# A change to a kernel

A Trainium2 kernel in raw Bass for eight cores. Each change is traced through the code before it is run; then its result is given, and at the end why.

## The inputs

From the reference program:

~~~python
D_MODEL = 1024
BATCH = 8
SEQ = 4096
DEPTH = 2
D_CONV = D_MODEL
CONV_WIDTH = 3
RET_HEADS = 4
RET_QK_DIM = 128
RET_V_DIM = 256
RET_QK = RET_HEADS * RET_QK_DIM
RET_V = RET_HEADS * RET_V_DIM
CHUNK = 128
ROPE_BASE = 10000.0
D_FF = 4 * D_MODEL
EPS = 1e-6
MAX_START = 1024
IN_SIZES = (D_CONV, D_CONV, D_CONV, RET_QK, RET_QK, RET_V, RET_V, D_MODEL, D_MODEL)
D_IN = 3 * D_CONV + 2 * RET_QK + 2 * RET_V + 2 * D_MODEL
def setup_inputs(seed: int = 0) -> dict:
    key = jax.random.key(seed)
    ks = jax.random.split(key, 14)
    f32 = jnp.float32
    def dense(k, fan_in, fan_out):
        return jax.random.normal(k, (DEPTH, fan_in, fan_out), f32) * (fan_in ** -0.5)
    def gain(k, shape):
        return 1.0 + 0.02 * jax.random.normal(k, shape, f32)
    x = jax.random.normal(ks[0], (BATCH, SEQ, D_MODEL), f32)
    start = jax.random.randint(ks[1], (BATCH, 1), 0, MAX_START, dtype=jnp.int32)
    positions = (start + jnp.arange(SEQ, dtype=jnp.int32)[None, :]).astype(jnp.int32)
    return {
        "x": x,
        "positions": positions,
        "norm_mix": gain(ks[2], (DEPTH, D_MODEL)),
        "w_in": dense(ks[3], D_MODEL, D_IN),
        "conv_w": jax.random.normal(ks[4], (DEPTH, CONV_WIDTH, D_CONV), f32) * (CONV_WIDTH ** -0.5),
        "w_conv_out": dense(ks[5], D_CONV, D_MODEL),
        "ret_norm": gain(ks[6], (DEPTH, RET_V)),
        "w_ret_out": dense(ks[7], RET_V, D_MODEL),
        "w_o": dense(ks[8], D_MODEL, D_MODEL),
        "norm_mlp": gain(ks[9], (DEPTH, D_MODEL)),
        "w_up": dense(ks[10], D_MODEL, D_FF),
        "w_down": dense(ks[11], D_FF, D_MODEL),
        "norm_final": gain(ks[12], (D_MODEL,)),
    }
~~~

## The kernel

This version passes the check below. Parts that the changes do not touch are left out, as marked.

~~~python
import numpy as np
from collections import deque
from contextlib import ExitStack
import concourse.bass as bass
import concourse.mybir as mybir
from concourse.bass_utils import run_bass_kernel_spmd
F32 = mybir.dt.float32
BF16 = mybir.dt.bfloat16
I32 = mybir.dt.int32
AF = mybir.ActivationFunctionType
ALU = mybir.AluOpType
PI = float(np.pi)
P = 128
T = 512
G = 4
D = 1024
L = 2
H = 4
EPS = 1e-6
NB = 4
NBLK = 38
CAST_AHEAD = 10
N_CAST_SEM = 12
O_CB, O_CC, O_CU, O_Q, O_K, O_V, O_G, O_GA, O_GB = 0, 1024, 2048, 3072, 3584, 4096, 5120, 6144, 7168
C_ID = 0
C_MASK = 128
C_DQ = 640
C_DK = 656
C_INVF = 672
C_MH = 736
NCONST = 740
GC4 = [float((1.0 - 2.0 ** (-5.0 - h)) ** 512.0) for h in range(4)]
PL = 48
P_NF = L * PL
NPAR = P_NF + 1024
B_CONVA, B_Q, B_K, B_V, B_CONVB, B_G, B_E, B_WO, B_MLP = 0, 3, 4, 5, 7, 10, 12, 20, 22
def layer_blocks():
    blocks = []
    chunks = []
    for c in range(8):
        chunks += [("w_in", 0, O_CC + c * 128, 128), ("w_in", 0, O_CU + c * 128, 128), ("w_in", 0, O_CB + c * 128, 128)]
    for j in range(3):
        blocks.append(chunks[4 * j:4 * j + 4])
    for off in (O_Q, O_K, O_V, O_V + 512):
        blocks.append([("w_in", 0, off, 512)])
    for j in range(3, 6):
        blocks.append(chunks[4 * j:4 * j + 4])
    for off in (O_G, O_G + 512):
        blocks.append([("w_in", 0, off, 512)])
    for c in range(8):
        blocks.append([("w_conv_out", 0, c * 128, 128), ("w_ret_out", 0, c * 128, 128),
                       ("w_in", 0, O_GA + c * 128, 128), ("w_in", 0, O_GB + c * 128, 128)])
    for cb in range(2):
        blocks.append([("w_o", 0, cb * 512, 512)])
    for hf in range(2):
        for j in range(4):
            blocks.append([("w_up", 0, (hf * 4 + j) * 512, 512)])
        for cb in range(2):
            for kg in range(2):
                blocks.append([("w_down", (hf * 16 + kg * 8) * 128, cb * 512, 512)])
    assert len(blocks) == NBLK
    return blocks
def conv_block(c, kind):
    n = 3 * (c % 4) + kind
    return (B_CONVA if c < 4 else B_CONVB) + n // 4, n % 4
class Count:
    def __init__(self, sem):
        self.sem = sem
        self.n = 0
        self.at = {}
    def mark(self, event, by=1):
        self.n += by
        self.at[event] = self.n
class Banks:
    def __init__(self):
        self.order = deque(range(8))
        self.turns = [0] * 8
        self.at = {}
    def take(self, group):
        b = self.order.popleft()
        t = self.turns[b]
        self.turns[b] += 1
        self.at[group] = (b, t)
        return b, t
    def put(self, b):
        self.order.append(b)
def pass_steps(it, l, ntiles):
    p = it * L + l
    s = []
# ... lines 90 to 94 left out
    if l == 0 and it + 1 < ntiles:
        s.append(("load_x", it + 1))
    s += [("q", p, g) for g in range(G)]
    s += [("k", p, g) for g in range(G)]
    s += [("v", p, vb, g) for vb in range(2) for g in range(G)]
    s += [("conv", p, c) for c in range(4, 8)]
    if l == L - 1 and it + 1 < ntiles:
        s.append(("pos", it + 1))
    fill = [("gp", p, gb, g) for gb in range(2) for g in range(G)]
    fill += [(k, p, c) for c in range(3) for k in ("ga", "yc", "gb")]
    order = ("A0 A1 f f B0 D0 U0 B1 C0 A2 f f D1 U1 B2 N0 C1 A3 f f D2 U2 B3 M0 N1 C2 f f "
             "D3 M1 N2 E0 C3 f f M2 N3 E1 U3 f f M3 E2 f f f f E3 f")
    for w in order.split():
        if w == "f":
            s.append(fill.pop(0))
        else:
            s.append(("ret" + w[0], p, int(w[1])))
    s += fill
    for c in range(8):
        if c >= 3:
            s += [("ga", p, c), ("yc", p, c), ("gb", p, c)]
        s.append(("yr", p, c))
    wo = [("wo", p, cb, g) for cb in range(2) for g in range(G)]
    raw = [("raw", p, g) for g in range(G)]
    tr2 = [("tr2", p, g) for g in range(G)]
    s += wo[:5] + [raw[0], wo[5], raw[1], tr2[0], wo[6], raw[2], tr2[1], wo[7], raw[3], tr2[2], tr2[3]]
    s.append(("stats2", p))
    for hf in range(2):
        s += [("up", p, hf, j) for j in range(16)]
# ... lines 124 to 138 left out
def build(ntiles=8):
    S_TOK = ntiles * T
    NP = ntiles * L
    nc = bass.Bass("TRN2", target_bir_lowering=False)
    x_d = nc.dram_tensor("x", [S_TOK, D], F32, kind="ExternalInput").ap()
    pos_d = nc.dram_tensor("pos", [1, S_TOK], I32, kind="ExternalInput").ap()
    cst_d = nc.dram_tensor("cst", [P, NCONST], F32, kind="ExternalInput").ap()
    par_d = nc.dram_tensor("par", [P, NPAR], F32, kind="ExternalInput").ap()
    wd = {
        "w_in": nc.dram_tensor("w_in", [L, D, 8192], F32, kind="ExternalInput").ap(),
        "w_conv_out": nc.dram_tensor("w_conv_out", [L, D, D], F32, kind="ExternalInput").ap(),
        "w_ret_out": nc.dram_tensor("w_ret_out", [L, D, D], F32, kind="ExternalInput").ap(),
        "w_o": nc.dram_tensor("w_o", [L, D, D], F32, kind="ExternalInput").ap(),
        "w_up": nc.dram_tensor("w_up", [L, D, 4096], F32, kind="ExternalInput").ap(),
        "w_down": nc.dram_tensor("w_down", [L, 4096, D], F32, kind="ExternalInput").ap(),
    }
    out_d = nc.dram_tensor("out", [S_TOK, D], F32, kind="ExternalOutput").ap()
    wbf_d = nc.dram_tensor("wbf", [L * NBLK * P, 4096], BF16).ap()
    LB = layer_blocks()
    NBF = L * NBLK
    NSTREAM = ntiles * L * NBLK
    steps = [s for it in range(ntiles) for l in range(L) for s in pass_steps(it, l, ntiles)]
    with ExitStack() as st:
        def sb(name, shape, dt):
            return st.enter_context(nc.sbuf_tensor("sb_" + name, shape, dt))
        def sem(name):
            return st.enter_context(nc.semaphore(name))
# ... lines 166 to 168 left out
        fm = sb("fm", [P, 32, T], BF16)
        x_sbs = [sb("x_sb%d" % i, [P, G, D], F32) for i in range(2)]
        xs_bf = [sb("xs%d" % i, [P, D], BF16) for i in range(2)]
        wring = [sb("wr%d" % i, [P, 4096], BF16) for i in range(NB)]
        scr = [sb("scr%d" % i, [P, T], F32) for i in range(6)]
        zbuf = [sb("zb%d" % i, [P, T + 2], F32) for i in range(2)]
# ... lines 175 to 195 left out
        rstd = sb("rstd", [P, G], F32)
        ssq2 = sb("ssq2", [P, G], F32)
        rstd2 = sb("rstd2", [P, G], F32)
        ps = [st.enter_context(nc.psum_tensor("bk%d" % i, [P, 512], F32)) for i in range(8)]
        maskT = cst[:, C_MASK:C_MASK + 512]
        mhalf = cst[:, C_MH:C_MH + 1]
        bank_full = [sem("bank_full%d" % i) for i in range(8)]
        bank_free = [sem("bank_free%d" % i) for i in range(8)]
        banks = Banks()
        bank = banks.at
        const_in = Count(sem("const_in"))
        param_in = Count(sem("param_in"))
        x_in = Count(sem("x_in"))
        pos_in = Count(sem("pos_in"))
        slot_full = [Count(sem("slot_full%d" % i)) for i in range(NB)]
        cast_done = [Count(sem("cast_done%d" % i)) for i in range(N_CAST_SEM)]
        out_done = [Count(sem("out_done%d" % i)) for i in range(2)]
        setup_done = Count(sem("setup_done"))
        ssq_done = Count(sem("ssq_done"))
        ms_done = Count(sem("ms_done"))
        rstd_done = Count(sem("rstd_done"))
        xs_done = Count(sem("xs_done"))
        ssq2_done = Count(sem("ssq2_done"))
        rstd2_done = Count(sem("rstd2_done"))
        posf_done = Count(sem("posf_done"))
        ang_step = Count(sem("ang_step"))
        trig_done = Count(sem("trig_done"))
        tab_done = Count(sem("tab_done"))
# ... lines 224 to 234 left out
        gn_done = Count(sem("gn_done"))
        nrm_done = Count(sem("nrm_done"))
        gated_done = Count(sem("gated_done"))
        merged_done = Count(sem("merged_done"))
        relu_done = Count(sem("relu_done"))
        sqp_done = Count(sem("sqp_done"))
        sqv_done = Count(sem("sqv_done"))
        fin_act = Count(sem("fin_act"))
        fin_dve = Count(sem("fin_dve"))
        def evac(eng, group):
            b, t = bank[group]
            return bank_free[b], t + 1
        last_use = {}
        def tensor_program():
            pe = nc.tensor
            fresh = set()
            def weights(i):
                slot = i % NB
                if i not in fresh:
                    fresh.add(i)
                    pe.wait_ge(slot_full[slot].sem, slot_full[slot].at[i])
                return wring[slot]
            def by_feature(group, w, quarter, src, halves=None):
                b, t = banks.take(group)
                if t:
                    pe.wait_ge(bank_free[b], t)
                for kc in range(8):
                    if halves is not None and kc % 4 == 0:
                        pe.wait_ge(*halves[kc // 4])
                    ins = pe.matmul(ps[b][:, :], lhsT=w[:, kc * 512 + quarter * P: kc * 512 + (quarter + 1) * P],
                                    rhs=fm[:, src + kc, :], start=(kc == 0), stop=(kc == 7))
                ins.then_inc(bank_full[b], 1)
                banks.put(b)
            def by_token(group, ws, src, g, halves=None):
                b, t = banks.take(group)
                if t:
                    pe.wait_ge(bank_free[b], t)
                n = 8 * len(ws)
                for i in range(n):
                    if halves is not None and i % (n // 2) == 0:
                        for h in halves[i // (n // 2)]:
                            pe.wait_ge(*h)
                    ins = pe.matmul(ps[b][:, :], lhsT=fm[:, src + i, g * P:(g + 1) * P],
                                    rhs=ws[i // 8][:, (i % 8) * 512:(i % 8 + 1) * 512], start=(i == 0), stop=(i == n - 1))
                ins.then_inc(bank_full[b], 1)
                banks.put(b)
            def to_features(group, src, half):
                b, t = banks.take(group)
                if t:
                    pe.wait_ge(bank_free[b], t)
                tp = ps[b][:].bitcast(BF16)
                for j in range(4):
                    c = half * 4 + j
                    ins = pe.transpose(out=tp[:, j * P:(j + 1) * P], in_=src[:, c * P:(c + 1) * P], identity=ident[:])
                ins.then_inc(bank_full[b], 1)
                banks.put(b)
            state_banks = [None, None]
            for s in steps:
# ... lines 293 to 303 left out
                elif kind in ("tr", "tr2"):
                    p, g = s[1:]
                    if p == 0 and g == 0 and kind == "tr":
                        pe.wait_ge(setup_done.sem, setup_done.at["ident"])
                    pe.wait_ge(xs_done.sem, xs_done.at[("raw" if kind == "tr2" else "pre", p, g)])
                    for half in range(2):
                        to_features((kind, p, g, half), xs_bf[g % 2], half)
                elif kind == "conv":
                    p, c = s[1:]
                    for k3 in range(3):
                        blk, quarter = conv_block(c, k3)
                        w = weights(p * NBLK + blk)
                        need = [evac(pe, ("tr", p, 3, 0)), evac(pe, ("tr", p, 3, 1))] if c == 0 and k3 == 0 else None
                        by_feature((("cc", "cu", "cb")[k3], p, c), w, quarter, 0, need)
# ... lines 318 to 361 left out
                elif kind == "retD":
                    p, g = s[1:]
                    for hp in range(2):
# ... lines 365 to 370 left out
                        for hh in range(2):
                            h = hp * 2 + hh
                            first = (g == 0 and hh == 0)
                            ins = pe.matmul(ps[b][:, hh * 256:(hh + 1) * 256], lhsT=kr[:, g, h * P:(h + 1) * P],
                                            rhs=v_bf[:, g, h * 256:(h + 1) * 256], start=first, stop=True,
                                            skip_group_check=(not first))
                        if g < G - 1:
                            ins.then_inc(qk_mm.sem, 1)
                            qk_mm.mark((p, g, hp))
                        else:
                            ins.then_inc(bank_full[b], 1)
                elif kind == "retC":
# ... lines 383 to 407 left out
                        banks.put(b)
                elif kind == "retU":
                    if s[2] == G - 1:
                        for hp in range(2):
                            banks.put(state_banks[hp][0])
                elif kind == "retE":
                    p, g = s[1:]
                    pe.wait_ge(gated_done.sem, gated_done.at[(p, g)])
                    for half in range(2):
                        to_features(("retE", p, g, half), gated[g % 2], half)
                elif kind in ("ga", "gb", "yc", "yr"):
                    p, c = s[1:]
                    w = weights(p * NBLK + B_E + c)
                    if kind == "yc":
                        if c == 0:
                            pe.wait_ge(*evac(pe, ("cb", p, 7)))
                        by_feature(s, w, 0, 8)
                    elif kind == "yr":
                        if c == 0:
                            pe.wait_ge(*evac(pe, ("retE", p, G - 1, 0)))
                            pe.wait_ge(*evac(pe, ("retE", p, G - 1, 1)))
                        by_feature(s, w, 1, 16)
                        last_use[p * NBLK + B_E + c] = s
                    else:
                        by_feature(s, w, 2 if kind == "ga" else 3, 0)
                elif kind == "wo":
                    p, cb, g = s[1:]
                    i = p * NBLK + B_WO + cb
                    w = weights(i)
                    need = None
                    if cb == 0 and g == 0:
                        need = [[(merged_done.sem, merged_done.at[(p, 3)])], [(merged_done.sem, merged_done.at[(p, 7)])]]
                    by_token(s, [w], 24, g, need)
                    last_use[i] = s
                elif kind == "up":
                    p, hf, j = s[1:]
                    i = p * NBLK + B_MLP + hf * 8 + j // 4
                    need = None
                    if hf == 0 and j == 0:
                        need = [evac(pe, ("tr2", p, 3, 0)), evac(pe, ("tr2", p, 3, 1))]
                    by_feature(s, weights(i), j % 4, 0, need)
                    last_use[i] = s
                elif kind == "down":
                    p, hf, cb, g = s[1:]
                    i = p * NBLK + B_MLP + hf * 8 + 4 + cb * 2
                    ws = [weights(i), weights(i + 1)]
                    need = None
                    if cb == 0 and g == 0:
                        need = [[(sqp_done.sem, sqp_done.at[(p, hf, 6)]), (sqv_done.sem, sqv_done.at[(p, hf, 7)])],
                                [(sqp_done.sem, sqp_done.at[(p, hf, 14)]), (sqv_done.sem, sqv_done.at[(p, hf, 15)])]]
                    by_token(s, ws, 8, g, need)
                    last_use[i] = last_use[i + 1] = s
                yield
        def scalar_program():
            act = nc.scalar
            for s in steps:
# ... lines 464 to 468 left out
                    angr = scr[1][:, :].rearrange("p (t n) -> p t n", t=2)
                    act.activation(out=sinb[:].rearrange("p g i -> p (g i)"), in_=angr[:, 0, :], func=AF.Sin).then_inc(
                        trig_done.sem, 1)
                    trig_done.mark((s[1], "sin"))
                    act.activation(out=cosb[:].rearrange("p g i -> p (g i)"), in_=angr[:, 1, :], func=AF.Sin).then_inc(
                        trig_done.sem, 1)
                    trig_done.mark((s[1], "cos"))
                elif kind in ("pre", "final"):
                    if kind == "pre":
                        p, g = s[1:]
                        it = p // L
                        if p % L == 0:
                            act.wait_ge(x_in.sem, x_in.at[it])
                        else:
                            act.wait_ge(*evac(act, ("down", p - 1, 1, 1, g)))
                    else:
                        it, g = s[1:]
                        act.wait_ge(*evac(act, ("down", it * L + L - 1, 1, 1, g)))
                    x_sb = x_sbs[it % 2]
                    if kind == "pre" and g >= 2:
                        b, t = bank[("tr", p, g - 2, 1)]
                        act.wait_ge(bank_full[b], t + 1)
                    elif kind == "pre" and p > 0:
                        b, t = bank[("tr2", p - 1, g + 2, 1)]
                        act.wait_ge(bank_full[b], t + 1)
# ... lines 494 to 503 left out
                    if kind == "pre":
                        act.activation(out=xs_bf[g % 2][:], in_=x_sb[:, g, :], func=AF.Copy, scale=rstd[:, g:g + 1]).then_inc(
                            xs_done.sem, 1)
                        xs_done.mark(s)
                    else:
                        k = out_done[g % 2]
                        if k.n:
                            act.wait_ge(k.sem, k.n)
# ... lines 512 to 514 left out
                elif kind == "raw":
                    p, g = s[1:]
                    act.wait_ge(*evac(act, ("wo", p, 1, g)))
                    if g >= 2:
                        b, t = bank[("tr2", p, g - 2, 1)]
                    else:
                        b, t = bank[("tr", p, g + 2, 1)]
                    act.wait_ge(bank_full[b], t + 1)
                    act.activation(out=xs_bf[g % 2][:], in_=x_sbs[p // L % 2][:, g, :], func=AF.Copy).then_inc(xs_done.sem, 1)
                    xs_done.mark(s)
                elif kind == "stats2":
                    p = s[1]
                    for g in range(G):
                        b, t = bank[("retE", p, 2 + g % 2, 1)]
                        act.wait_ge(bank_full[b], t + 1)
                        if g >= 2:
                            act.wait_ge(ssq2_done.sem, ssq2_done.at[(p, g - 2)])
                        act.activation(out=gated[g % 2][:], in_=x_sbs[p // L % 2][:, g, :], func=AF.Square,
                                       accum_out=ssq2[:, g:g + 1]).then_inc(ssq2_done.sem, 1)
                        ssq2_done.mark((p, g))
# ... lines 535 to 598 left out
                elif kind in ("ga", "gb"):
# ... lines 600 to 604 left out
                    elif c == 2:
                        act.wait_ge(*evac(act, ("gp", p, 1, 2 if kind == "ga" else 3)))
                    i = 2 * (c % 3) + (kind == "gb")
                    act.activation(out=scr[i][:], in_=ps[b][:, :], func=AF.Sigmoid).then_inc(bank_free[b], 1)
# ... lines 609 to 618 left out
                yield
        def vector_program():
            dve = nc.vector
            for l in range(L):
# ... lines 623 to 633 left out
            for s in steps:
# ... lines 635 to 643 left out
                elif kind == "tables":
# ... lines 645 to 683 left out
                    dve.wait_ge(ang_step.sem, ang_step.at[(it, "cos")])
                    dve.tensor_scalar(out=angr, in0=angr, scalar1=-PI, scalar2=PI, op0=ALU.max, op1=ALU.min).then_inc(ang_step.sem, 1)
                    ang_step.mark((it, "clamped"))
                    yield
# ... lines 688 to 826 left out
                elif kind == "retM":
# ... lines 828 to 835 left out
                    nrm_done.mark((p, g))
                elif kind in ("yc", "yr"):
                    p, c = s[1:]
                    i = 2 * (c % 3) + (kind == "yr")
                    b, t = bank[s]
                    dve.wait_ge(bank_full[b], t + 1)
                    dve.wait_ge(*evac(dve, ("ga" if kind == "yc" else "gb", p, c)))
                    dve.tensor_tensor(out=scr[i][:], in0=ps[b][:, :], in1=scr[i][:], op=ALU.mult).then_inc(bank_free[b], 1)
                elif kind == "wo":
                    p, cb, g = s[1:]
                    x_sb = x_sbs[p // L % 2]
                    b, t = bank[s]
                    dve.wait_ge(bank_full[b], t + 1)
# ... lines 849 to 857 left out
                elif kind == "down":
                    p, hf, cb, g = s[1:]
                    x_sb = x_sbs[p // L % 2]
                    b, t = bank[s]
                    dve.wait_ge(bank_full[b], t + 1)
                    if hf == 0 and cb == 0 and g == 0:
                        dve.wait_ge(rstd2_done.sem, rstd2_done.at[(p, "inv")])
                    if hf == 1 and g == 0 and cb == 0:
                        dve.wait_ge(*evac(dve, ("down", p, 0, 1, G - 1)))
                    dve.scalar_tensor_tensor(out=x_sb[:, g, cb * 512:(cb + 1) * 512], in0=ps[b][:, :], scalar=rstd2[:, g:g + 1],
                                             in1=x_sb[:, g, cb * 512:(cb + 1) * 512], op0=ALU.mult, op1=ALU.add).then_inc(bank_free[b], 1)
                yield
        def gpsimd_program():
            pool = nc.gpsimd
            cast = [0]
            def casts_up_to(n):
                while cast[0] <= min(n, NBF - 1):
                    sid = cast[0]
                    l, j = divmod(sid, NBLK)
                    done = cast_done[sid % N_CAST_SEM]
                    if done.n:
                        pool.wait_ge(done.sem, done.n)
                    off = 0
                    for (name, row0, col0, ncols) in LB[j]:
                        src = wd[name][l, row0:row0 + 8 * P, col0:col0 + ncols].rearrange("(kc p) c -> p kc c", p=P)
                        dst = wbf_d[sid * P:(sid + 1) * P, :].rearrange("p (kc c) -> p kc c", kc=8)[:, :, off:off + ncols]
                        pool.dma_start(out=dst, in_=src).then_inc(done.sem, 16)
                        done.mark(sid, 16)
                        off += ncols
                    cast[0] += 1
            casts_up_to(NB - 1 + CAST_AHEAD)
            yield
            for n, s in enumerate(steps):
                kind = s[0]
                for i in released.get(n, ()):
                    if i + NB < NBF:
                        casts_up_to(i + NB + CAST_AHEAD)
                if kind in ("pre", "final"):
                    g = s[2]
                    pool.wait_ge(ms_done.sem, ms_done.at[s])
                    pool.tensor_tensor(out=rstd[:, g:g + 1], in0=rstd[:, g:g + 1], in1=mhalf, op=ALU.pow).then_inc(rstd_done.sem, 1)
                    rstd_done.mark(s)
                elif kind == "conv":
                    p, c = s[1:]
                    if p == 0 and c == 0:
                        pool.wait_ge(setup_done.sem, setup_done.at["halo"])
                    z = zbuf[c % 2]
                    if p * 8 + c >= 2:
                        pp, cc = divmod(p * 8 + c - 2, 8)
                        pool.wait_ge(tap_done.sem, tap_done.at[(pp, cc, 0)])
                    if p >= L:
                        pool.wait_ge(halo_out.sem, (p - L) * 8 + c + 1)
                    pool.tensor_copy(out=z[:, 0:2], in_=halo[:, p % L, c, :]).then_inc(halo_in.sem, 1)
                    pool.wait_ge(*evac(pool, ("cu", p, c)))
                    pool.wait_ge(halo_in.sem, p * 8 + c + 1)
                    pool.tensor_copy(out=halo[:, p % L, c, :], in_=z[:, T:T + 2]).then_inc(halo_out.sem, 1)
                elif kind in ("q", "k"):
                    p, g = s[1:]
                    i = g % 2 * 2
                    pa = scr[i][:, :].rearrange("p (t h i) -> p t h i", t=2, h=H)
                    pb = scr[i + 1][:, :].rearrange("p (t h i) -> p t h i", t=2, h=H)
                    out4 = (qr if kind == "q" else kr)[:, g, :].rearrange("p (h t i) -> p h t i", h=H, t=2)
                    pool.wait_ge(*evac(pool, s))
                    pool.tensor_tensor(out=out4[:, :, 0, :], in0=pa[:, 0], in1=pb[:, 0], op=ALU.subtract)
                    pool.tensor_tensor(out=out4[:, :, 1, :], in0=pa[:, 1], in1=pb[:, 1], op=ALU.add).then_inc(rot_done.sem, 1)
                    rot_done.mark(s)
                elif kind == "retN":
                    p, g = s[1:]
                    pool.wait_ge(bn_step.sem, bn_step.at[(p, g, "var")])
                    pool.tensor_tensor(out=gn_r[g % 2][:], in0=gn_r[g % 2][:], in1=cst[:, C_MH:C_MH + 4], op=ALU.pow).then_inc(
                        gn_done.sem, 1)
                    gn_done.mark((p, g))
                elif kind == "retM":
                    p, g = s[1:]
                    pool.wait_ge(nrm_done.sem, nrm_done.at[(p, g)])
                    pool.wait_ge(*evac(pool, ("gp", p, 1, g)))
                    if g >= 2:
                        b, t = bank[("retE", p, g - 2, 1)]
                        pool.wait_ge(bank_full[b], t + 1)
                    elif p > 0:
                        pool.wait_ge(ssq2_done.sem, ssq2_done.at[(p - 1, G - 1)])
                    pool.tensor_tensor(out=gated[g % 2][:], in0=on32[g % 2][:], in1=gg_bf[:, g, :], op=ALU.mult).then_inc(
                        gated_done.sem, 1)
                    gated_done.mark((p, g))
                elif kind == "yr":
                    p, c = s[1:]
                    pool.wait_ge(*evac(pool, ("yc", p, c)))
                    pool.wait_ge(*evac(pool, ("yr", p, c)))
                    i = 2 * (c % 3)
                    pool.tensor_tensor(out=fm[:, 24 + c, :], in0=scr[i][:], in1=scr[i + 1][:], op=ALU.add).then_inc(merged_done.sem, 1)
                    merged_done.mark((p, c))
                elif kind == "up":
                    p, hf, j = s[1:]
                    if j % 2 == 0:
                        pool.wait_ge(*evac(pool, s))
                        pool.tensor_tensor(out=fm[:, 8 + j, :], in0=scr[j % 6][:], in1=scr[j % 6][:], op=ALU.mult).then_inc(
                            sqp_done.sem, 1)
                        sqp_done.mark((p, hf, j))
                yield
        def sync_program():
            sp = nc.sync
            def load(i):
                slot = slot_full[i % NB]
                sid = i % NBF
                done = cast_done[sid % N_CAST_SEM]
                sp.wait_ge(done.sem, done.at[sid])
                if i >= NB:
                    b, t = bank[last_use[i - NB]]
                    sp.wait_ge(bank_full[b], t + 1)
                    sp.wait_ge(slot.sem, slot.at[i - NB])
                sp.dma_start(out=wring[i % NB][:], in_=wbf_d[sid * P:(sid + 1) * P, :]).then_inc(slot.sem, 16)
                slot.mark(i, 16)
            def load_x(it):
                if it >= 2:
                    sp.wait_ge(fin_act.sem, fin_act.at[("final", it - 2, G - 1)])
                for g in range(G):
                    sp.dma_start(out=x_sbs[it % 2][:, g, :], in_=x_d[it * T + g * P:it * T + (g + 1) * P, :]).then_inc(x_in.sem, 16)
                x_in.mark(it, 16 * G)
            sp.dma_start(out=cst[:], in_=cst_d).then_inc(const_in.sem, 16)
            const_in.mark(0, 16)
            sp.dma_start(out=par[:], in_=par_d).then_inc(param_in.sem, 16)
            param_in.mark(0, 16)
            yield
            for i in range(NB):
                load(i)
            load_x(0)
            yield
            for n, s in enumerate(steps):
                kind = s[0]
                if kind == "load_x":
                    load_x(s[1])
                elif kind == "pos":
                    it = s[1]
                    if it > 0:
                        sp.wait_ge(posf_done.sem, posf_done.at[it - 1])
                    sp.dma_start(out=posi[:], in_=pos_d[:, it * T:(it + 1) * T]).then_inc(pos_in.sem, 16)
                    pos_in.mark(it, 16)
                elif kind == "final":
                    it, g = s[1:]
                    done = out_done[g % 2]
                    r0 = it * T + g * P
                    sp.wait_ge(fin_dve.sem, fin_dve.at[s])
                    sp.dma_start(out=out_d[r0:r0 + P, :], in_=on32[g % 2][:]).then_inc(done.sem, 16)
                    done.mark(s, 16)
                for i in released.get(n, ()):
                    if i + NB < NSTREAM:
                        load(i + NB)
                yield
            for done in out_done + cast_done + slot_full:
                sp.wait_ge(done.sem, done.n)
        released = {}
        for n, s in enumerate(steps):
            if s[0] == "conv":
                p, c = s[1:]
                for k3 in range(3):
                    blk, quarter = conv_block(c, k3)
                    if quarter == 3:
                        released.setdefault(n, []).append(p * NBLK + blk)
            elif s[0] in ("q", "k") and s[2] == G - 1:
                released[n] = [s[1] * NBLK + (B_Q if s[0] == "q" else B_K)]
            elif s[0] in ("v", "gp") and s[3] == G - 1:
                released[n] = [s[1] * NBLK + (B_V if s[0] == "v" else B_G) + s[2]]
            elif s[0] == "yr":
                released[n] = [s[1] * NBLK + B_E + s[2]]
            elif s[0] == "wo" and s[3] == G - 1:
                released[n] = [s[1] * NBLK + B_WO + s[2]]
            elif s[0] == "up" and s[3] % 4 == 3:
                released[n] = [s[1] * NBLK + B_MLP + s[2] * 8 + s[3] // 4]
            elif s[0] == "down" and s[4] == G - 1:
                i = s[1] * NBLK + B_MLP + s[2] * 8 + 4 + s[3] * 2
                released[n] = [i, i + 1]
        tensor, scalar, vector, gpsimd, sync = (tensor_program(), scalar_program(), vector_program(), gpsimd_program(),
                                                sync_program())
        next(sync)
        next(vector)
        next(gpsimd)
        next(sync)
        for s in steps:
# ... lines 1036 to 1056 left out
            elif s[0] == "retU" and s[2] == G - 1:
# ... lines 1058 to 1063 left out
                next(sync)
            else:
                next(tensor)
                next(scalar)
# ... lines 1068 to 1070 left out
        next(sync, None)
    return nc
def make_consts():
    c = np.zeros((P, NCONST), np.float64)
    c[:, C_ID:C_ID + 128] = np.eye(128)
# ... lines 1076 to 1086 left out
    return c.astype(np.float32)
def make_params(norm_mix, conv_w, ret_norm, norm_mlp, norm_final):
    p = np.zeros((P, NPAR), np.float32)
    for l in range(L):
        o = l * PL
        p[:, o + 0:o + 8] = np.asarray(norm_mix[l]).reshape(8, P).T
        p[:, o + 8:o + 16] = np.asarray(ret_norm[l]).reshape(8, P).T
        p[:, o + 16:o + 24] = np.asarray(norm_mlp[l]).reshape(8, P).T
        p[:, o + 24:o + 48] = np.asarray(conv_w[l]).reshape(3, 8, P).transpose(2, 1, 0).reshape(P, 24)
    p[:, P_NF:P_NF + D] = np.asarray(norm_final)[None, :]
    return p
_NC_CACHE = {}
def kernel(x, positions, norm_mix, w_in, conv_w, w_conv_out, ret_norm, w_ret_out, w_o, norm_mlp, w_up, w_down, norm_final):
    x = np.asarray(x, np.float32)
    B, S_, _ = x.shape
# ... lines 1102 to 1124 left out
~~~

## The check

Each version is built for the chip and then run in the instruction-level simulator with its race detector on. The run must end, and the outputs must be finite and agree with the reference within bounds. A version can fail by a data race, a semaphore race, a deadlock, NaN or inf, wrong values, a read of memory that it has not written, or a refusal by the build. The simulator fills memory that was never written with NaN and refuses most reads of bytes that still belong to an earlier tile.

## Change 1, to the kernel above

~~~diff
--- before.py
+++ after.py
@@ -19,8 +19,7 @@
 EPS = 1e-6
 NB = 4
 NBLK = 38
-CAST_AHEAD = 10
-N_CAST_SEM = 12
+KEEP_AT_ONCE = 2
 O_CB, O_CC, O_CU, O_Q, O_K, O_V, O_G, O_GA, O_GB = 0, 1024, 2048, 3072, 3584, 4096, 5120, 6144, 7168
 C_ID = 0
 C_MASK = 128
@@ -36,20 +35,20 @@
 B_CONVA, B_Q, B_K, B_V, B_CONVB, B_G, B_E, B_WO, B_MLP = 0, 3, 4, 5, 7, 10, 12, 20, 22
 def layer_blocks():
     blocks = []
-    chunks = []
-    for c in range(8):
-        chunks += [("w_in", 0, O_CC + c * 128, 128), ("w_in", 0, O_CU + c * 128, 128), ("w_in", 0, O_CB + c * 128, 128)]
-    for j in range(3):
-        blocks.append(chunks[4 * j:4 * j + 4])
-    for off in (O_Q, O_K, O_V, O_V + 512):
-        blocks.append([("w_in", 0, off, 512)])
-    for j in range(3, 6):
-        blocks.append(chunks[4 * j:4 * j + 4])
+    for half in range(2):
+        pieces = []
+        for pair in range(2):
+            for off in (O_CC, O_CU, O_CB):
+                pieces.append(("w_in", 0, off + (half * 2 + pair) * 256, 256))
+        blocks += [[pieces[2 * j], pieces[2 * j + 1]] for j in range(3)]
+        if half == 0:
+            for off in (O_Q, O_K, O_V, O_V + 512):
+                blocks.append([("w_in", 0, off, 512)])
     for off in (O_G, O_G + 512):
         blocks.append([("w_in", 0, off, 512)])
-    for c in range(8):
-        blocks.append([("w_conv_out", 0, c * 128, 128), ("w_ret_out", 0, c * 128, 128),
-                       ("w_in", 0, O_GA + c * 128, 128), ("w_in", 0, O_GB + c * 128, 128)])
+    for pair in range(4):
+        blocks.append([("w_conv_out", 0, pair * 256, 256), ("w_ret_out", 0, pair * 256, 256)])
+        blocks.append([("w_in", 0, O_GA + pair * 256, 256), ("w_in", 0, O_GB + pair * 256, 256)])
     for cb in range(2):
         blocks.append([("w_o", 0, cb * 512, 512)])
     for hf in range(2):
@@ -61,8 +60,11 @@
     assert len(blocks) == NBLK
     return blocks
 def conv_block(c, kind):
-    n = 3 * (c % 4) + kind
-    return (B_CONVA if c < 4 else B_CONVB) + n // 4, n % 4
+    n = 3 * (c % 4 // 2) + kind
+    return (B_CONVA if c < 4 else B_CONVB) + n // 2, n % 2 * 2 + c % 2
+def merge_block(c, kind):
+    n = ("yc", "yr", "ga", "gb").index(kind)
+    return B_E + c // 2 * 2 + n // 2, n % 2 * 2 + c % 2
 class Count:
     def __init__(self, sem):
         self.sem = sem
@@ -205,10 +207,11 @@
         bank = banks.at
         const_in = Count(sem("const_in"))
         param_in = Count(sem("param_in"))
-        x_in = Count(sem("x_in"))
+        x_in = [Count(sem("x_in%d" % i)) for i in range(2)]
         pos_in = Count(sem("pos_in"))
         slot_full = [Count(sem("slot_full%d" % i)) for i in range(NB)]
-        cast_done = [Count(sem("cast_done%d" % i)) for i in range(N_CAST_SEM)]
+        slot_cast = [Count(sem("slot_cast%d" % i)) for i in range(NB)]
+        slot_kept = [Count(sem("slot_kept%d" % i)) for i in range(NB)]
         out_done = [Count(sem("out_done%d" % i)) for i in range(2)]
         setup_done = Count(sem("setup_done"))
         ssq_done = Count(sem("ssq_done"))
@@ -244,16 +247,18 @@
         def evac(eng, group):
             b, t = bank[group]
             return bank_free[b], t + 1
+        def landed(i):
+            k = slot_cast[i % NB] if i in slot_cast[i % NB].at else slot_full[i % NB]
+            return k.sem, k.at[i]
         last_use = {}
         def tensor_program():
             pe = nc.tensor
             fresh = set()
             def weights(i):
-                slot = i % NB
                 if i not in fresh:
                     fresh.add(i)
-                    pe.wait_ge(slot_full[slot].sem, slot_full[slot].at[i])
-                return wring[slot]
+                    pe.wait_ge(*landed(i))
+                return wring[i % NB]
             def by_feature(group, w, quarter, src, halves=None):
                 b, t = banks.take(group)
                 if t:
@@ -417,19 +422,20 @@
                         to_features(("retE", p, g, half), gated[g % 2], half)
                 elif kind in ("ga", "gb", "yc", "yr"):
                     p, c = s[1:]
-                    w = weights(p * NBLK + B_E + c)
+                    blk, quarter = merge_block(c, kind)
+                    w = weights(p * NBLK + blk)
+                    last_use[p * NBLK + blk] = s
                     if kind == "yc":
                         if c == 0:
                             pe.wait_ge(*evac(pe, ("cb", p, 7)))
-                        by_feature(s, w, 0, 8)
+                        by_feature(s, w, quarter, 8)
                     elif kind == "yr":
                         if c == 0:
                             pe.wait_ge(*evac(pe, ("retE", p, G - 1, 0)))
                             pe.wait_ge(*evac(pe, ("retE", p, G - 1, 1)))
-                        by_feature(s, w, 1, 16)
-                        last_use[p * NBLK + B_E + c] = s
+                        by_feature(s, w, quarter, 16)
                     else:
-                        by_feature(s, w, 2 if kind == "ga" else 3, 0)
+                        by_feature(s, w, quarter, 0)
                 elif kind == "wo":
                     p, cb, g = s[1:]
                     i = p * NBLK + B_WO + cb
@@ -478,7 +484,7 @@
                         p, g = s[1:]
                         it = p // L
                         if p % L == 0:
-                            act.wait_ge(x_in.sem, x_in.at[it])
+                            act.wait_ge(x_in[it % 2].sem, x_in[it % 2].at[it])
                         else:
                             act.wait_ge(*evac(act, ("down", p - 1, 1, 1, g)))
                     else:
@@ -869,29 +875,31 @@
                 yield
         def gpsimd_program():
             pool = nc.gpsimd
-            cast = [0]
-            def casts_up_to(n):
-                while cast[0] <= min(n, NBF - 1):
-                    sid = cast[0]
-                    l, j = divmod(sid, NBLK)
-                    done = cast_done[sid % N_CAST_SEM]
-                    if done.n:
-                        pool.wait_ge(done.sem, done.n)
-                    off = 0
-                    for (name, row0, col0, ncols) in LB[j]:
-                        src = wd[name][l, row0:row0 + 8 * P, col0:col0 + ncols].rearrange("(kc p) c -> p kc c", p=P)
-                        dst = wbf_d[sid * P:(sid + 1) * P, :].rearrange("p (kc c) -> p kc c", kc=8)[:, :, off:off + ncols]
-                        pool.dma_start(out=dst, in_=src).then_inc(done.sem, 16)
-                        done.mark(sid, 16)
-                        off += ncols
-                    cast[0] += 1
-            casts_up_to(NB - 1 + CAST_AHEAD)
+            def load_cast(i):
+                slot = slot_cast[i % NB]
+                kept = slot_kept[i % NB]
+                if i >= NB:
+                    b, t = bank[last_use[i - NB]]
+                    pool.wait_ge(bank_full[b], t + 1)
+                    pool.wait_ge(*landed(i - NB))
+                if i - NB in kept.at:
+                    pool.wait_ge(kept.sem, kept.at[i - NB])
+                l, j = divmod(i % NBF, NBLK)
+                off = 0
+                for (name, row0, col0, ncols) in LB[j]:
+                    src = wd[name][l, row0:row0 + 8 * P, col0:col0 + ncols].rearrange("(kc p) c -> p kc c", p=P)
+                    dst = wring[i % NB][:].rearrange("p (kc c) -> p kc c", kc=8)[:, :, off:off + ncols]
+                    pool.dma_start(out=dst, in_=src).then_inc(slot.sem, 16)
+                    slot.mark(i, 16)
+                    off += ncols
+            for i in range(NB):
+                load_cast(i)
             yield
             for n, s in enumerate(steps):
                 kind = s[0]
                 for i in released.get(n, ()):
-                    if i + NB < NBF:
-                        casts_up_to(i + NB + CAST_AHEAD)
+                    if cast_now(i + NB):
+                        load_cast(i + NB)
                 if kind in ("pre", "final"):
                     g = s[2]
                     pool.wait_ge(ms_done.sem, ms_done.at[s])
@@ -959,28 +967,38 @@
             def load(i):
                 slot = slot_full[i % NB]
                 sid = i % NBF
-                done = cast_done[sid % N_CAST_SEM]
-                sp.wait_ge(done.sem, done.at[sid])
-                if i >= NB:
-                    b, t = bank[last_use[i - NB]]
-                    sp.wait_ge(bank_full[b], t + 1)
-                    sp.wait_ge(slot.sem, slot.at[i - NB])
+                first = sid if kept_in(sid) == 0 else sid + NBF
+                kept = slot_kept[first % NB]
+                sp.wait_ge(kept.sem, kept.at[first])
+                b, t = bank[last_use[i - NB]]
+                sp.wait_ge(bank_full[b], t + 1)
+                sp.wait_ge(*landed(i - NB))
                 sp.dma_start(out=wring[i % NB][:], in_=wbf_d[sid * P:(sid + 1) * P, :]).then_inc(slot.sem, 16)
                 slot.mark(i, 16)
+            def keep(i):
+                kept = slot_kept[i % NB]
+                sid = i % NBF
+                sp.wait_ge(*landed(i))
+                if kept.n:
+                    sp.wait_ge(kept.sem, kept.n)
+                sp.dma_start(out=wbf_d[sid * P:(sid + 1) * P, :], in_=wring[i % NB][:]).then_inc(kept.sem, 16)
+                kept.mark(i, 16)
             def load_x(it):
                 if it >= 2:
                     sp.wait_ge(fin_act.sem, fin_act.at[("final", it - 2, G - 1)])
                 for g in range(G):
-                    sp.dma_start(out=x_sbs[it % 2][:, g, :], in_=x_d[it * T + g * P:it * T + (g + 1) * P, :]).then_inc(x_in.sem, 16)
-                x_in.mark(it, 16 * G)
+                    sp.dma_start(out=x_sbs[it % 2][:, g, :], in_=x_d[it * T + g * P:it * T + (g + 1) * P, :]).then_inc(
+                        x_in[it % 2].sem, 16)
+                x_in[it % 2].mark(it, 16 * G)
             sp.dma_start(out=cst[:], in_=cst_d).then_inc(const_in.sem, 16)
             const_in.mark(0, 16)
             sp.dma_start(out=par[:], in_=par_d).then_inc(param_in.sem, 16)
             param_in.mark(0, 16)
             yield
+            load_x(0)
             for i in range(NB):
-                load(i)
-            load_x(0)
+                if kept_in(i) == 0:
+                    keep(i)
             yield
             for n, s in enumerate(steps):
                 kind = s[0]
@@ -1000,25 +1018,35 @@
                     sp.dma_start(out=out_d[r0:r0 + P, :], in_=on32[g % 2][:]).then_inc(done.sem, 16)
                     done.mark(s, 16)
                 for i in released.get(n, ()):
-                    if i + NB < NSTREAM:
+                    if cast_now(i + NB):
+                        if kept_in((i + NB) % NBF) == (i + NB) // NBF:
+                            keep(i + NB)
+                    elif i + NB < NSTREAM:
                         load(i + NB)
                 yield
-            for done in out_done + cast_done + slot_full:
+            for done in out_done + slot_kept + slot_cast + slot_full:
                 sp.wait_ge(done.sem, done.n)
+        def kept_in(sid):
+            return 0 if sid % KEEP_AT_ONCE == 0 else 1
+        def cast_now(i):
+            return i // NBF <= kept_in(i % NBF) and i < NSTREAM
         released = {}
         for n, s in enumerate(steps):
             if s[0] == "conv":
                 p, c = s[1:]
-                for k3 in range(3):
-                    blk, quarter = conv_block(c, k3)
-                    if quarter == 3:
-                        released.setdefault(n, []).append(p * NBLK + blk)
+                blk = p * NBLK + (B_CONVA if c < 4 else B_CONVB)
+                if c % 4 == 1:
+                    released[n] = [blk]
+                elif c % 4 == 3:
+                    released[n] = [blk + 1, blk + 2]
             elif s[0] in ("q", "k") and s[2] == G - 1:
                 released[n] = [s[1] * NBLK + (B_Q if s[0] == "q" else B_K)]
             elif s[0] in ("v", "gp") and s[3] == G - 1:
                 released[n] = [s[1] * NBLK + (B_V if s[0] == "v" else B_G) + s[2]]
             elif s[0] == "yr":
-                released[n] = [s[1] * NBLK + B_E + s[2]]
+                if s[2] % 2 == 1:
+                    i = s[1] * NBLK + B_E + s[2] - 1
+                    released[n] = [i, i + 1]
             elif s[0] == "wo" and s[3] == G - 1:
                 released[n] = [s[1] * NBLK + B_WO + s[2]]
             elif s[0] == "up" and s[3] % 4 == 3:
~~~

### Trace

1. The diff, in order.
- Constants: `CAST_AHEAD` and `N_CAST_SEM` go; `KEEP_AT_ONCE = 2` comes.
- `layer_blocks`, `conv_block`, `merge_block`: conv and merge blocks hold two pieces of 256 columns.
- Semaphores: `x_in` is split in two; `cast_done` gives way to `slot_cast` and `slot_kept`, four each.
- `landed(i)`: picks the semaphore that filled a slot; used by `weights`.
- Merge matmuls: block and quarter come from `merge_block`; `last_use` is set at every use.
- Scalar: waits on the split `x_in`.
- Gpsimd: `load_cast` casts straight into `wring`.
- Sync: `load` is rewritten; `keep` copies `wring` to `wbf_d`.
- `released`, `cast_now`, `kept_in` and the final waits change.

2. Do the blocks still number 38? 3 conv, 4 q/k/v, 3 conv, 2 gate, 8 merge, 2 wo and 16 MLP make 38. `NBF` is 76. Pieces per half are CC0, CU0, CB0, CC1, CU1, CB1. For c=2, kind 0: n=3, block 1, quarter 2, so column 256 of the block, where CC1 begins. For c=7, kind 2: n=5, block B_CONVB+2, quarter 3, the last 128 columns. For `gb`, c=5: n=3, block B_E+5, quarter 3, the second half of O_GB pair 2. Indices match the data.

3. Are slots released too early? Conv block 0 ends with cu at c=1; block 1 holds CB0 and CC1 and ends at c=3; block 2 ends at c=3. The new list releases at c%4==1 and 3, which agrees. Where `last_use` is set for conv is left out (kernel). Merge blocks 12 and 13 are released at `yr` c=1. The fill steps already use c=2, thus blocks 14 and 15: four live blocks in four slots. Blocks 16 and 17, needed at c=4, are queued at `yr` c=1, before it. This fits.

4. Can Pool's new waits close a cycle? At step n, Pool waits for PE's group of a released block, then for `landed(i - NB)` and perhaps `kept`. At `q` g=3 it waits for that matmul group, whose PE work needs no later Pool operation. At `down`, PE needs `sqp_done`, which Pool issued at earlier `up` steps. At `yr` c=1, merged output is first needed by `wo`. `keep(i)` needs a cast that Pool issues without needing that same keep. No cycle appears in the printed lines; the driver's call order is partly left out (kernel).

5. Are the new DMAs legal? The cast from F32 to BF16 is issued from gpsimd; the Trainium skill on DMA ties casts to SWDGE. The destination starts with 128 partitions and steps 512 elements within a row of 4096, so it stays inside the tile. `keep` and `load` move BF16 to BF16 on sync. All legal.

6. Semaphores. Two pieces of one cast add 32 to `slot_cast`, and consumers wait for the total, since `mark` overwrites `at[i]`. The next cast of the slot waits on `landed(i - NB)`. Successive keeps in one slot wait for `kept.n`. For `x_in[0]`, tile 2 comes after `fin_act` of tile 0; tile 1 has its own semaphore. `load(76)` waits for `slot_kept[0]` at 16, a level sync itself already saw before issuing later keeps. No ambiguous wait is established.

7. Does every new writer of a slot wait for the keep that reads it? On Pool: `if i - NB in kept.at: pool.wait_ge(kept.sem, kept.at[i - NB])`. With i=4, block 0 was kept, so `slot_kept[0] >= 16` is awaited before overwriting. That path closes.

8. The other writer is sync's `load`. It first runs when `cast_now` is false: i=76, since `kept_in(0)` is 0 and 76//76 is 1. The slot is 76%4=0, and its occupant is block 72: even, cast in tile 0, and passed to `keep(72)`, whose DMA reads `wring[0]`.

9. `load(76)` sets `first = 0` and waits `kept.sem, kept.at[0]`, which is 16. By then `keep(0)`, `keep(4)` up to `keep(68)` make eighteen keeps, total 288; `keep(72)` brings 304. The wait for 16 is met without `keep(72)`. Next come `bank_full` for the last matmul on block 72, and `landed(72)`, the cast's arrival. Neither follows from the end of `keep(72)`. Then `sp.dma_start(out=wring[0]...)` writes the bytes the keep reads.

10. Could something between them order the two? Sync next issues `keep(74)` on slot 2 and waits on `slot_kept[2]`; 73 and 75 are casts without a keep in tile 0. Pool's wait on a kept value for 72 would belong to a cast of 76, which is not made. Nothing observes 304 before `load(76)`. PE's reading of block 72 takes time but signals nothing about the DMA.

11. Does the common sync queue supply the order? The Trainium skill on DMA says nothing orders DMAs across the 16 engines, that completion is not FIFO per issuing engine, and that the completion semaphore is the order an author has. It does say that when a later descriptor on one engine's queue completes, an earlier one has finished reading, a guarantee inside one queue only; no line here ties the two transfers' shares of each partition to one engine. So no wait orders the read and write, even if they rarely overlap in time.

12. Is it the only place? `load(78)` repeats it over `keep(74)`. In tile 2, `load(153)` waits for `keep(77)` yet overwrites slot 1 while `keep(149)` may be reading; `load(155)` repeats that. A middle trip such as `load(80)` follows a load, so no keep is involved. DRAM is safe: each load waits for the keep that wrote its row.

13. Weighing: block layout, releases, cast legality and waits on Pool hold. The fault met first is the unordered pair `keep(72)` and `load(76)` on `wring[0]`; the waits are missing on every schedule, and a detector that judges by semaphores should report it at the start of tile 1. The doubt is whether same-queue order is credited for a read followed by a write. The forecast is a data race.

Verdict before the run: it fails with a data race (chance of passing: 22 in 100).

### Result

The version passed the check.

## Why change 1 passed

A near version failed with a semaphore race:

~~~text
SemaphoreRace: Activation (I-112) waits for semaphore $118 x_in >= 64, which can be met by SP (I-60) (incremented it to 16), SP (I-61) (incremented it to 32), SP (I-62) (incremented it to 48), SP (I-63) (incremented it to 64) and also by SP (I-411) (incremented it to 80), SP (I-412) (incremented it to 96), SP (I-413) (incremented it to 112), SP (I-414) (incremented it to 128): on hardware the wait may pass after either.
~~~

From that version to this one (the hunks that bear on the fault; 6 others are left out):

~~~diff
--- before.py
+++ after.py
@@ -208,7 +208,8 @@
         const_in = Count(sem("const_in"))
         param_in = Count(sem("param_in"))
-        x_in = Count(sem("x_in"))
+        x_in = [Count(sem("x_in%d" % i)) for i in range(2)]
         pos_in = Count(sem("pos_in"))
         slot_full = [Count(sem("slot_full%d" % i)) for i in range(NB)]
+        slot_cast = [Count(sem("slot_cast%d" % i)) for i in range(NB)]
         slot_kept = [Count(sem("slot_kept%d" % i)) for i in range(NB)]
         out_done = [Count(sem("out_done%d" % i)) for i in range(2)]
@@ -482,5 +485,5 @@
                         it = p // L
                         if p % L == 0:
-                            act.wait_ge(x_in.sem, x_in.at[it])
+                            act.wait_ge(x_in[it % 2].sem, x_in[it % 2].at[it])
                         else:
                             act.wait_ge(*evac(act, ("down", p - 1, 1, 1, g)))
@@ -986,6 +988,7 @@
                     sp.wait_ge(fin_act.sem, fin_act.at[("final", it - 2, G - 1)])
                 for g in range(G):
-                    sp.dma_start(out=x_sbs[it % 2][:, g, :], in_=x_d[it * T + g * P:it * T + (g + 1) * P, :]).then_inc(x_in.sem, 16)
-                x_in.mark(it, 16 * G)
+                    sp.dma_start(out=x_sbs[it % 2][:, g, :], in_=x_d[it * T + g * P:it * T + (g + 1) * P, :]).then_inc(
+                        x_in[it % 2].sem, 16)
+                x_in[it % 2].mark(it, 16 * G)
             sp.dma_start(out=cst[:], in_=cst_d).then_inc(const_in.sem, 16)
             const_in.mark(0, 16)
~~~

The place most easily broken is the input-load count. The near version failed because Activation's wait `x_in >= 64` (I-112) could be met by SP's loads I-60 to I-63 or by the next tile's I-411 to I-414, which raised the same semaphore to 128. The rule for a `>=` wait that counts DMA increments, as here, is that an increment that the wait did not count must be ordered after the wait or after the increments that it counted; here it was ordered after neither.

Now `x_in = [Count(sem("x_in%d" % i)) for i in range(2)]` sends tile 1's loads to the other semaphore. Tile 2 returns to the first one only after `sp.wait_ge(fin_act.sem, fin_act.at[("final", it - 2, G - 1)])`; the Activation wait for tile 0 precedes that final step. All four loads together give 64.

The other risk is `keep(72)` followed by `load(76)` on `wring[0]`. No semaphore wait orders them, yet the detector reported nothing. A likely ground is the shared SP queue. The Trainium skill on DMA says that on one engine's queue descriptors start in order, and that once a later one completes an earlier one has finished reading. It gives one partition split for a transfer to 128 partitions, HWDGE on trn2 included. On a shared engine that speaks for a read followed by a write. The pass does not settle the chip.

The trace in hindsight. Step 11 is right that no wait orders the two, but it passed over the printed split when it said "no line here ties the two transfers' shares of each partition to one engine". The Trainium skill on DMA prints `engine = 8 * (partition >> 6) + ((partition >> 2) & 7)` and says HWDGE on trn2 splits such a transfer the same way. Both DMAs are issued by `sp.dma_start` over 128 partitions with identical row shapes, so their shares plausibly fall on the same engines. The page states the split for a transfer to 128 partitions, so applying it to the keep, which reads SBUF, remains an inference.

Step 13 is false: it held that a detector "that judges by semaphores should report it" and forecast a data race, which assumed the checker's rule without support; step 13 itself named the doubt. The counts in steps 8, 9 and 12 recount correctly: eighteen keeps to 288, then 304. Step 6 closed the `x_in` wait rightly, though it did not spell out that tile 1's early loads were the danger.

To carry over. When loads for the next tile may be issued before the current tile's wait, check that their increments are ordered after that wait or after the increments it counts, or that they raise another semaphore whose reuse is ordered in the same way. For a DMA read followed by a DMA write of the same SBUF tile on one HWDGE queue, check the queue's read order and the partition split before forecasting a race.
